# A change to a kernel

A Trainium2 kernel in raw Bass. Each change is traced through the code before it is run; then its result is given, and at the end why.

## The inputs

From the reference program:

~~~python
D_MODEL = 1024
BATCH = 1
SEQ = 512
DEPTH = 1
CHUNK = 64
POOL_WIDTH = 1024
POOL_WINDOWS = (2, 4, 8, 16)
POOL_GROUPS = len(POOL_WINDOWS)
POOL_GROUP_WIDTH = POOL_WIDTH // POOL_GROUPS
HGRN_WIDTH = 1024
HGRN_EXPAND = 128
HGRN_HEADS = HGRN_WIDTH // HGRN_EXPAND
HGRN_HEAD_V = HGRN_WIDTH // HGRN_HEADS
MIX_WIDTH = POOL_WIDTH + HGRN_WIDTH
IN_WIDTH = 2 * POOL_WIDTH + 4 * HGRN_WIDTH
EPS = 1e-6
N_BRANCH = 4
BRANCH_WIDTH = 512
Q_BLOCK = 128
GM_GROUPS = 4
GM_CHUNK = 128
GM_GROUP_DIM = BRANCH_WIDTH // GM_GROUPS
DSA_HEADS = 4
DSA_HEAD_DIM = BRANCH_WIDTH // DSA_HEADS
DSA_LATENT = 128
IDX_HEADS = 4
IDX_DIM = 64
TOPK_MAX = 256
CONV_WIDTH = 3
FOX_HEADS = 4
FOX_HEAD_DIM = BRANCH_WIDTH // FOX_HEADS
W = BRANCH_WIDTH
IN_SPLITS = (
    W, W, W,
    W, DSA_LATENT, IDX_HEADS * IDX_DIM, IDX_DIM, IDX_HEADS, W,
    W, W, W, W,
    W, W, W, FOX_HEADS, W,
    N_BRANCH * D_MODEL,
)
IN_WIDTH_2 = sum(IN_SPLITS)
_drawn_inputs = setup_inputs
def setup_inputs(seed=0):
    out = dict(first_inputs(seed))
    for name, value in second_inputs(seed + 1).items():
        if name != "x":
            out[name + "_2"] = value
    return out
def setup_inputs(seed=0):
    import zlib
    import numpy as np
    out = dict(_drawn_inputs(seed))
    spreads = {}
    factors = {'ada_b': 4.162,
     'pool_scale': 5.148,
     'hgrn_norm_w': 4.024,
     'norm_post_w': 3.37,
     'gm_ln_g_2': 21.889,
     'gm_ln_b_2': 51.127,
     'gm_b_s_2': 10.353,
     'dsa_kv_g_2': 8.0,
     'fox_b_f_2': 29.96}
    for name, (base, spread) in spreads.items():
        noise = np.random.default_rng([zlib.crc32(name.encode()), seed]).standard_normal(out[name].shape)
        drawn = base * np.exp(spread * noise) if base else spread * noise
        out[name] = __import__('jax').numpy.asarray(drawn.astype(out[name].dtype))
    for name, factor in factors.items():
        out[name] = (out[name] * factor).astype(out[name].dtype)
    return out
~~~

## The kernel

This version passes the check below. Parts that the changes do not touch are left out, as marked.

~~~python
import numpy as np
import concourse.bass as bass
from concourse import mybir
from contextlib import ExitStack
P = 128
S = 512
TT = S // P
D = 1024
KT = D // P
HEADS = 8
C = 64
NC = S // C
# ... lines 13 to 22 left out
for kt in range(1, KT):
    FETCH += [("fk", kt)] + [("ada", j) for j in (2 * kt + 2, 2 * kt + 3) if j < 2 * KT]
# ... lines 25 to 38 left out
for j in range(KT):
# ... lines 40 to 42 left out
FETCH += ORDER[KT:]
UNIT = {u: n for n, u in enumerate(ORDER)}
FIRST_PAIR, LAST_PAIR = 2, 2 * KT - 1
# ... lines 46 to 63 left out
BY_ACT = {kt: [0, 1] for kt in range(2, KT)}
# ... lines 65 to 93 left out
def to_split(k):
    if k < KT - 1:
        return [k + 1] if k < KT - 2 else [KT - 1, KT]
    return [KT + 1, KT + 2] if k == KT - 1 else [k + AHEAD] if k + AHEAD < len(USED) else []
# ... lines 98 to 156 left out
def program(nc, dram, out):
    f32, f32r, bf16, i32 = mybir.dt.float32, mybir.dt.float32r, mybir.dt.bfloat16, mybir.dt.int32
    ALU, ACT, AX = mybir.AluOpType, mybir.ActivationFunctionType, mybir.AxisListType
    with ExitStack() as ctx:
        top = [16512]
        def at(name, offset, shape, dt=f32):
            return nc.alloc_sbuf_tensor_at(name, shape, dt, offset=offset)
# ... lines 164 to 169 left out
        ident = fixed("ident", [P, P])
# ... lines 171 to 179 left out
        gate_post = at("gate_post", R_GP, [P, D])
# ... lines 181 to 183 left out
        R_HT = take(32768)
        R_B, R_K, R_Q, R_V, R_MP = (take(16384) for _ in range(5))
        R_G = take(4096)
# ... lines 187 to 190 left out
        silu_c, ss, rstd, mod, scale_a, low_b, one_low, tmp8 = (
# ... lines 192 to 198 left out
            return small[:, _c[0] - n:_c[0]]
        ss_h, rstd_h, ss_kv, rstd_kv, ss_o, rstd_o = (cols(n) for n in (4, 4, 4, 4, 8, 8))
        top_max, top_neg, row_sum, row_inv = cols(32), cols(32), cols(32), cols(32)
        bn, bn_mean, rstd_v, cum_q, idx_w, top8, bf_col, pick_f, forget_tok = (
            cols(n) for n in (24, 8, 4, 16, 16, 8, 1, 8, 16))
        x_in = at("x_in", R_V, [P, TT, D])
# ... lines 205 to 210 stand in the diff
        hT_lo = at("hT_lo", R_HT + 16384, [P, KT, S], f32r)
        junk = at("junk", R_X, [P, D])
        idx = at("idx", R_X + 4096, [P, 2, B], i32)
        later = at("later", R_X + 4608, [P, B])
        forget_g = at("forget_g", R_B, [P, HEADS, S])
        attn = [at("attn0", R_ATT, [P, HEADS // 2, S]), at("attn1", R_B, [P, HEADS // 2, S])]
# ... lines 217 to 221 left out
        values = at("values", R_V, [P, TT, D])
# ... lines 223 to 226 left out
        silu_out = at("silu_out", R_G, [P, 2, S])
        silu_e = at("silu_e", R_0 + 1792, [P, S])
        mix_pool = at("mix_pool", R_MP, [P, KT, S])
# ... lines 230 to 238 left out
        mixp_hi = at("mixp_hi", R_Q, [P, KT, S], f32r)
        mixp_lo = at("mixp_lo", R_MP, [P, KT, S], f32r)
        y_left = at("y_left", R_ATT, [P, TT, S])
        x_again = at("x_again", R_V, [P, TT, D])
        x2_at = at("x2", R_B, [P, TT, D])
        x2 = [x2_at[:, t, :] for t in range(TT)]
        gate_row = at("gate_row", R_HT + 16384, [P, D])
        post_row = at("post_row", R_HT + 20480, [P, D])
        kv_row = at("kv_row", R_H + 8192, [P, P])
        norm_row = at("norm_row", R_H, [P, D])
        x2_normed = at("x2_normed", R_K, [P, TT, D])
        left_squares, y_squares = at("left_squares", R_X, [P, TT, S]), at("y_squares", R_X + 4096, [P, S])
        first_hi, first_lo = at("first_hi", R_G, [P, U], f32r), at("first_lo", R_G + 4096, [P, U], f32r)
        x2_squares = at("x2_squares", R_H + 4096, [P, D])
        M = R_G
# ... lines 254 to 289 left out
        m_full = at("m_full", M, [P, KT, S])
        m_hi, m_lo = at("m_hi", R_K, [P, KT, S], f32r), at("m_lo", R_Q, [P, KT, S], f32r)
        h_squares = at("h_squares", R_MP, [P, TT, S])
        final_row = at("final_row", R_V, [P, D])
# ... lines 294 to 303 left out
        x2_kept = nc.dram_tensor("x2_kept", (S, D), f32, kind="Internal").ap()
        assert M + 33024 <= nc.sbuf_usable_end, (M, nc.sbuf_usable_end)
        acc = [ctx.enter_context(nc.psum_tensor(f"acc{n}", [P, S], f32)) for n in range(4)]
        side = [ctx.enter_context(nc.psum_tensor(f"side{n}", [P, S], f32)) for n in range(4)]
        def sem(name):
            return ctx.enter_context(nc.semaphore(name))
# ... lines 310 to 314 left out
        hi_made, lo_made = sem("hi_made"), sem("lo_made")
        ada_summed, strip_weighed, mod_ready = sem("ada_summed"), sem("strip_weighed"), sem("mod_ready")
        unit_used = sem("unit_used")
        freed = {"act": sem("freed_act"), "dve": sem("freed_dve")}
        act_chain, dve_chain, pool_chain = sem("act_chain"), sem("dve_chain"), sem("pool_chain")
        consts = sem("consts")
        c_exp, lb_exp, lb_diff = sem("c_exp"), sem("lb_exp"), sem("lb_diff")
# ... lines 322 to 327 stand in the diff
        f_made = sem("f_made")
        pad_clear, d_made, d_hi_made, d_lo_made = sem("pad_clear"), sem("d_made"), sem("d_hi_made"), sem("d_lo_made")
        silu_exp, silu_bound, silu_sig = sem("silu_exp"), sem("silu_bound"), sem("silu_sig")
        f_bound, f_sig = sem("f_bound"), sem("f_sig")
        level_x = sem("level_x")
        scores_made, level_copied, outer_copied = sem("scores_made"), sem("level_copied"), sem("outer_copied")
        near_clear, attn_clear = sem("near_clear"), sem("attn_clear")
# ... lines 335 to 397 left out
        def banks_of(p):
            return side if p % 2 == 0 else acc
# ... lines 400 to 407 left out
        def _(sp):
            for kind, j in FETCH:
                if kind == "x":
                    sp.dma_start(x_in[:, j, :], dram["x"][j * P:(j + 1) * P, :]).then_inc(x_here[j], 16)
# ... lines 412 to 427 left out
                if kind == "gate_ada":
                    src = dram["ada_w"][j * P:(j + 1) * P, 2 * D:3 * D]
# ... lines 430 to 440 left out
        def _(pool):
            done = [0]
            def then(ins):
                done[0] += 1
                ins.then_inc(pool_chain, 1)
                pool.wait_ge(pool_chain, done[0])
            then(nc.gpsimd.memset(ident[:, :], 0.0))
            nc.gpsimd.affine_select(out=ident[:, :], in_=ident[:, :], compare_op=ALU.not_equal, fill=1.0, base=0,
# ... lines 449 to 463 left out
            pool.wait_ge(h_lo, KT)
# ... lines 465 to 496 left out
            for half in (slice(0, S), slice(S, D)):
# ... lines 498 to 502 left out
        def _(act):
            done = [0]
            def then(ins):
                done[0] += 1
                ins.then_inc(act_chain, 1)
                act.wait_ge(act_chain, done[0])
            def split_hi(k):
# ... lines 510 to 521 left out
                nc.scalar.activation(split_at(k)[0][:, 0:WIDTH.get(kind, U)], strip_of(k), ACT.Copy).then_inc(hi_made, 1)
            act.preload_act_table_set("natural_log_exp_and_others")
            act.dma_start(par[:, :], dram["par"]).then_inc(par_here, 16)
            act.wait_ge(par_here, 16)
            nc.scalar.activation(tmp8, par[:, PAR["c"]], ACT.Exp, scale=-1.0).then_inc(c_exp, 1)
            def square_x(t):
                act.wait_ge(x_here[t], 16)
# ... lines 529 to 536 stand in the diff
            act.wait_ge(x_squared, 1)
            rstd_of_x(1)
            for t in (2, 3):
                square_x(t)
                rstd_of_x(t)
            def copy_xT(kt):
                act.wait_ge(xT_made, kt) if kt < 7 else act.wait_ge(x7_made, 1)
# ... lines 544 to 551 stand in the diff
                act.wait_ge(xT_copied, XT_COPIES.index(kt) + 1)
                src = hT_full[:, kt, :]
                nc.scalar.activation(hT_hi[:, kt, :], src, ACT.Identity, scale=scale, bias=shift).then_inc(h_hi, 1)
                nc.scalar.activation(hT_full[:, kt, :], src, ACT.Identity, scale=scale, bias=shift).then_inc(h_full, 1)
            def weigh_strips(kt):
                j = 2 * kt
                act.wait_ge(ada_in[j % ADA_RING], 16 * (j // ADA_RING + 1))
                act.wait_ge(mod_summed, kt - 1)
                for strip in BY_ACT[kt]:
                    nc.scalar.activation(ada_acc[:, kt % 2, strip, :], ada_tile(j)[:, strip * 256:(strip + 1) * 256],
                                         ACT.Copy, scale=silu_c[:, strip:strip + 1]).then_inc(strip_weighed, 1)
# ... lines 563 to 567 left out
            nc.scalar.activation(one_low, low_b, ACT.Exp).then_inc(lb_exp, 1)
            def copy_out(dst, result, by, **more):
                nc.scalar.activation(dst, acc[result % 4][:, :], ACT.Copy, **more).then_inc(by, 1)
            def enter_second_block():
                def square_y(t):
                    wait_tile(act, ("wo", 15), t)
                    nc.scalar.activation(y_squares[:, :], acc[(RESULT["wo", 1] + t) % 4][:, :], ACT.Square,
                                         accum_out=ss_y[:, 4 + t:5 + t]).then_inc(y_squared, 1)
                def rstd_of_y(t):
                    act.wait_ge(y_squared, t + 1)
                    then(nc.scalar.activation(rstd_y[:, t:t + 1], ss_y[:, 4 + t:5 + t], ACT.Ln, scale=1.0 / D,
                                              bias=ss_y[:, 8 + t:9 + t]))
                    nc.scalar.activation(rstd_y[:, t:t + 1], rstd_y[:, t:t + 1], ACT.Exp, scale=-0.5).then_inc(y_rstd, 1)
                def rstd_of_x2(t):
                    act.wait_ge(x2_made, t + 1)
                    then(nc.scalar.activation(x2_squares[:, :], x2[t], ACT.Square, accum_out=ss_h[:, t:t + 1]))
                    then(nc.scalar.activation(rstd_h[:, t:t + 1], ss_h[:, t:t + 1], ACT.Ln, scale=1.0 / D, bias=EPS))
                    nc.scalar.activation(rstd_h[:, t:t + 1], rstd_h[:, t:t + 1], ACT.Exp, scale=-0.5).then_inc(x2_rstd, 1)
                def upper_h2(t):
                    for n in (2 * t, 2 * t + 1):
                        act.wait_ge(x2T_made, n + 1)
                        half = n % 2
                        nc.scalar.activation(hT_hi[:, 4 * half:4 * half + 4, t * P:(t + 1) * P],
                                             side[n % 4][:, :].rearrange("p (k s) -> p k s", s=P), ACT.Copy)\
# ... lines 592 to 612 left out
            def side_slot(slot):
                for s in TURN_AT.get(slot, []):
# ... lines 615 to 618 left out
                    nc.scalar.activation(probsT[:, s % 2, 0:w], side[2][:, 0:w], ACT.Copy).then_inc(bank2_read, 1)
                for s in SUM_AT.get(slot, []):
                    if s % 4 == 3:
                        q = s // 4
                        act.wait_ge(summed, s + 1)
                        if s < SPARSE:
                            if q:
                                act.wait_ge(turned, BANK2.index(("up", q - 1)) + 1)
                            nc.scalar.activation(lat_out[:, :], side[3][:, :], ACT.Copy).then_inc(bank3_read, 1)
                        else:
                            tok = slice((q % TT) * P, (q % TT + 1) * P)
                            nc.scalar.activation(y_raw["d"][:, :, tok], side[3][:, :].rearrange("p (h s) -> p h s", s=P),
                                                 ACT.Copy).then_inc(bank3_read, 1)
                if slot in UP_AT:
# ... lines 633 to 635 left out
                    nc.scalar.activation(y_raw["b"][:, :, q * P:(q + 1) * P],
                                         side[2][:, :].rearrange("p (h s) -> p h s", s=P), ACT.Copy).then_inc(bank2_read, 1)
                for s in SCORES_AT.get(slot, []):
# ... lines 639 to 642 left out
                    nc.scalar.activation(probs[:, s % 2, 0:w], side[s % 2][:, 0:w], ACT.Exp, bias=top_neg[:, s:s + 1],
                                         accum_out=row_sum[:, s:s + 1]).then_inc(exp_made, 1)
            def gate_sigmoid(n):
                act.wait_ge(silu_bound, n + 1)
                then(nc.scalar.activation(gate_e(n), gate_e(n), ACT.Ln))
                nc.scalar.activation(gate_e(n), gate_e(n), ACT.Exp, scale=-1.0).then_inc(silu_sig, 1)
            def upper_parts(kind, j, n):
                done_head = n - 2 if n else -1
                if done_head >= 0:
                    act.wait_ge(o_final, done_head + 1)
                    nc.scalar.activation(mixh_hi[done_head], o_sb[:, :], ACT.Copy).then_inc(mixh_hi_made, 1)
                if kind == "gh":
                    act.wait_ge(kT_made, j + 1)
                    wait_freed(act, RESULT["pw", 3] + 1)
                    nc.scalar.activation(mixp_hi[:, j, :], mix_pool[:, j, :], ACT.Copy).then_inc(mixp_hi_made, 1)
            def rstd_of_head(n):
                act.wait_ge(ms_made, n + 1)
                then(nc.scalar.activation(o_sq[:, :], side[3][:, :], ACT.Ln, scale=1.0 / P, bias=EPS))
                nc.scalar.activation(o_sq[:, :], o_sq[:, :], ACT.Exp, scale=-0.5).then_inc(o_rstd, 1)
            def copy_keys(n):
                act.wait_ge(kT_made, n + 1)
                nc.scalar.activation(k_decT[:, :, :], side[0][:, 0:S - P].rearrange("p (t k) -> p t k", t=TT - 1), ACT.Copy)\
# ... lines 665 to 667 left out
            def spread_near(pair):
# ... lines 669 to 671 left out
                for b in range(P // B):
                    nc.scalar.activation(blocks(attn[pair], b, b), near[pair][b * B:(b + 1) * B, :, :], ACT.Copy)
            def copy_outer(m):
                act.wait_ge(scores_made, m + 1)
                pair, l = m // NL, m % NL
                if l == NS:
                    ps = side[LEVEL_BANKS[m][0] % 4]
                    for b in (0, 2):
                        ins = nc.scalar.activation(blocks(attn[pair], b, b + 1),
                                                   ps[b * B:(b + 1) * B, :].rearrange("p (n s) -> p n s", s=B), ACT.Copy)
                    ins.then_inc(outer_copied, 1)
                else:
                    for i, use in enumerate(LEVEL_BANKS[m]):
                        nc.scalar.activation(
                            attn[pair][0:C, 2 * i:2 * i + 2, :].rearrange("p h (t o s) -> p (h t) o s", o=2, s=C)[:, :, 1, :],
                            side[use % 4][0:C, :].rearrange("p (n s) -> p n s", s=C), ACT.Copy).then_inc(outer_copied, 1)
# ... lines 688 to 690 left out
            for k, (kind, j) in enumerate(USED):
                if k + 2 < KT:
# ... lines 693 to 696 left out
                if k + 1 < KT:
# ... lines 698 to 705 left out
                if g is not None:
# ... lines 707 to 709 left out
                    nc.scalar.activation(d_hi[:, :, :], sums[(g + 1) % 2][:, :, 0:S], ACT.Copy).then_inc(d_hi_made, 1)
                for h in GATES_AT.get((kind, j), []):
                    act.wait_ge(f_bound, h + 1)
                    then(nc.scalar.activation(forget_g[:, h, :], forget_g[:, h, :], ACT.Ln))
                    nc.scalar.activation(forget_g[:, h, :], forget_g[:, h, :], ACT.Exp, scale=-1.0).then_inc(f_sig, 1)
# ... lines 715 to 724 left out
                for _ in range(finals_at(k)):
                    act.wait_ge(y_final, finals[0] + 1)
                    name, kt = FINAL[finals[0]]
                    nc.scalar.activation(y_hi[name][:, kt, :], y_tmp[:, :], ACT.Copy).then_inc(y_hi_made, 1)
                    finals[0] += 1
                if (kind, j) not in EARLIER and (kind, j) not in GROUP_ENDS and k >= KT and kind not in ("sa", "br"):
                    act.wait_ge(unit_used, k + 1)
                if (kind, j) == ("fk", KT - 1):
                    for h in range(HEADS - 1):
# ... lines 734 to 737 left out
                        nc.scalar.activation(forget_g[:, h, :], (acc + side)[h][:, :], ACT.Exp, scale=-1.0)\
                            .then_inc(freed["act"] if h < 4 else side_f_read, 1)
                if kind == "f":
                    nc.scalar.activation(forget_g[:, j, :], acc[RESULT[kind, j] % 4][:, :], ACT.Exp, scale=-1.0)\
                        .then_inc(freed["act"], 1)
                if kind == "q":
                    nc.scalar.activation(queries[:, j, :], acc[RESULT[kind, j] % 4][:, :], ACT.Copy)\
                        .then_inc(freed["act"], 1)
                if kind == "u":
                    if j >= 2:
                        act.wait_ge(d_lo_made, j // 2)
                    nc.scalar.activation(u_pad[:, j % 2, 16:], acc[RESULT[kind, j] % 4][:, :], ACT.Copy)\
                        .then_inc(freed["act"], 1)
                if kind in GATES:
                    if gates:
                        wait_freed(act, RESULT[GATE_ORDER[gates - 1]])
                    nc.scalar.activation(gate_e(gates), acc[RESULT[kind, j] % 4][:, :], ACT.Exp, scale=-1.0)\
# ... lines 755 to 765 left out
                if n in range(1, HEADS + 1):
# ... lines 767 to 770 left out
                    nc.scalar.activation(o_sb[:, :], side[3][:, :], ACT.Copy).then_inc(o_squared, 1)
                if (kind, j) == ("wo", 7):
                    for t in range(TT):
                        r = RESULT["wo", 0] + t
                        wait_tile(act, (kind, j), t)
                        nc.scalar.activation(y_left[:, t, :], acc[r % 4][:, :], ACT.Copy).then_inc(freed["act"], 1)
# ... lines 777 to 783 left out
                if (kind, j) == ("bs", 3):
# ... lines 785 to 793 left out
                    nc.scalar.activation(rstd_kv, rstd_kv, ACT.Exp, scale=-0.5).then_inc(lat_rstd, 1)
                if kind == "bq":
                    copy_out(lat_q[:, j, :], r, freed["act"])
                    if j == 0:
                        act.wait_ge(idxT_made, 1)
                        for n, dst in enumerate((latT[:, :], idx_qT[:, 0, :], idx_qT[:, 1, :], idx_kT[:, :])):
                            nc.scalar.activation(dst, side[n][:, :], ACT.Copy).then_inc(idxT_copied, 1)
# ... lines 801 to 814 left out
                if (kind, j) == ("av", 3):
# ... lines 816 to 821 left out
                    nc.scalar.activation(rstd_v, rstd_v, ACT.Exp, scale=-0.5).then_inc(bn_rstd, 1)
# ... lines 823 to 838 left out
                if slot == FORGET_AT:
                    act.wait_ge(fgt_abs, 1)
                    then(nc.scalar.activation(forget[:, 1, :], forget[:, 1, :], ACT.Exp, scale=-1.0))
                    nc.scalar.activation(forget[:, 1, :], forget[:, 1, :], ACT.Ln, bias=1.0).then_inc(fgt_ln, 1)
                    act.wait_ge(fgt_sum, 1)
                    nc.scalar.activation(forget_r[0:4, :], forget[:, 0, :], ACT.Copy, scale=-1.0).then_inc(fgt_hi, 1)
                if kind == "ga":
                    if j >= 2:
                        wait_freed(act, RESULT["br", (j - 2) // 2] + j % 2)
                    nc.scalar.activation(sig[:, j % 2, :], acc[r % 4][:, :], ACT.Sigmoid).then_inc(freed["act"], 1)
                if (kind, j) in (("dq", 2), ("dq", 3)):
                    n = j - 1
                    act.wait_ge(t_step, T_STEP[n, "full"])
                    nc.scalar.activation(t_hi[n][:, :, :], t_full[n][:, :, :], ACT.Copy).then_inc(t_hi_made, 1)
                if (kind, j) == ("ga", 3):
                    act.wait_ge(t_step, T_STEP[4, "full"])
                    nc.scalar.activation(t_hi[4][:, :, :], t_full[4][:, :, :], ACT.Copy).then_inc(t_hi_made, 1)
                    act.wait_ge(t_step, T_STEP[3, "full"])
                    nc.scalar.activation(quarter(hT_hi, 0, 1), t3_full[:, :, :], ACT.Copy).then_inc(t_hi_made, 1)
                p = j - FIRST_PAIR
                if kind == "sa":
# ... lines 860 to 862 left out
                    nc.scalar.activation(gate_a[:, 0:HALF], banks_of(j)[0][:, 0:HALF], ACT.Copy).then_inc(part_kept, 1)
                if kind == "sb":
                    nc.scalar.activation(gate_a[:, HALF:], banks_of(j)[0][:, 0:HALF], ACT.Copy).then_inc(part_kept, 1)
                if kind == "br" and p >= 0:
# ... lines 867 to 869 left out
                    nc.scalar.activation(gate_b[:, :], banks_of(j)[0][:, 0:HALF], ACT.Copy).then_inc(part_kept, 1)
# ... lines 871 to 892 left out
                if (kind, j) == ("w2", 7):
                    act.wait_ge(left_scaled, 1)
                    for t in range(TT):
# ... lines 896 to 898 left out
                        then(nc.scalar.activation(rstd_o[:, t:t + 1], ss_o[:, 4 + t:5 + t], ACT.Ln, scale=1.0 / D,
                                                  bias=rstd_o[:, 4 + t:5 + t]))
# ... lines 901 to 906 left out
        def _(dve):
            done = [0]
            def then(ins):
                done[0] += 1
                ins.then_inc(dve_chain, 1)
                dve.wait_ge(dve_chain, done[0])
            def add_ada(kind, j):
# ... lines 914 to 920 left out
                else:
                    nc.vector.scalar_tensor_tensor(out=gate_post[:, :], in0=raw[:, n % RING, :], scalar=silu_c[:, j:j + 1],
                                                   in1=gate_post[:, :], op0=ALU.mult, op1=ALU.add).then_inc(ada_summed, 1)
# ... lines 924 to 958 left out
            def modulate(kt):
                shift, scale = mod[:, kt:kt + 1], mod[:, 8 + kt:9 + kt]
# ... lines 961 to 965 left out
                nc.vector.scalar_tensor_tensor(out=scale_a[:, kt:kt + 1], in0=scale, scalar=1.0,
                                               in1=par[:, PAR["pre_w"]][:, kt:kt + 1], op0=ALU.add, op1=ALU.mult)\
                    .then_inc(scale_made, 1)
            def lower_h(kt):
                dve.wait_ge(h_full, kt + 1)
                dve.wait_ge(h_hi, kt + 1)
# ... lines 972 to 1007 left out
            def difference(dst, part, hi, lo, hi_less, lo_less):
                then(nc.vector.tensor_tensor(out=dst, in0=hi, in1=hi_less, op=ALU.subtract))
                then(nc.vector.tensor_tensor(out=part, in0=lo, in1=lo_less, op=ALU.subtract))
                nc.vector.tensor_tensor(out=dst, in0=dst, in1=part, op=ALU.add).then_inc(t_step, 1)
            def make_tokens(kind, j):
# ... lines 1013 to 1018 left out
                if (kind, j) == ("dq", 2):
                    dve.wait_ge(t_step, T_STEP[1, "full"])
                    then(nc.vector.tensor_tensor(out=full[2], in0=hi[1, 1], in1=full[1], op=ALU.subtract))
                    nc.vector.tensor_tensor(out=full[2], in0=full[2], in1=lo[1, 1], op=ALU.add).then_inc(t_step, 1)
# ... lines 1023 to 1039 left out
                if (kind, j) == ("br", 1):
                    dve.wait_ge(t_step, T_STEP[3, "full"])
                    dve.wait_ge(t_hi_made, 4)
                    nc.vector.tensor_tensor(out=quarter(hT_lo, 0, 1), in0=t3_full[:, :, :],
                                            in1=quarter(hT_hi, 0, 1).bitcast(f32), op=ALU.subtract).then_inc(t_step, 1)
# ... lines 1045 to 1075 left out
            def window_sums(g):
# ... lines 1077 to 1079 left out
                for r in range(g + 1):
                    dst, shift = sums[r % 2], 1 << r
                    reach += shift
                    then(nc.vector.tensor_tensor(out=dst[:, :, reach:], in0=src[:, :, reach:],
                                                 in1=src[:, :, reach - shift:16 + S - shift], op=ALU.add))
# ... lines 1085 to 1135 left out
            def bound_gate(n):
                dve.wait_ge(silu_exp, n + 1)
                nc.vector.tensor_scalar(gate_e(n), gate_e(n), 1.0, 1.0e19, ALU.add, ALU.min).then_inc(silu_bound, 1)
            def finish_gate(n, result, dst):
                dve.wait_ge(silu_sig, n + 1)
                ins = nc.vector.tensor_tensor(out=dst, in0=acc[result % 4][:, :], in1=gate_e(n), op=ALU.mult)
# ... lines 1142 to 1150 left out
            def chain_states(n):
# ... lines 1152 to 1155 left out
                for c in range(1, TT - 1):
                    ins = nc.vector.scalar_tensor_tensor(
                        out=states[:, c, :], in0=states[:, c - 1, :], scalar=decay[:, n, c - 1:c],
                        in1=side[1][:, c * P:(c + 1) * P], op0=ALU.mult, op1=ALU.add)
# ... lines 1160 to 1190 left out
            def enter_second_block():
                def make_x2(t):
                    r = RESULT["wo", 1] + t
                    dve.wait_ge(y_rstd, t + 1)
                    then(nc.vector.scalar_tensor_tensor(out=x2[t][:, S:D], in0=acc[r % 4][:, :],
                                                        scalar=rstd_y[:, t:t + 1], in1=gate_post[:, S:D],
                                                        op0=ALU.mult, op1=ALU.mult))
                    nc.vector.tensor_tensor(out=x2[t][:, S:D], in0=x2[t][:, S:D], in1=x_again[:, t, S:D], op=ALU.add)\
                        .then_inc(freed["dve"], 1)
                    nc.vector.scalar_tensor_tensor(out=x2[t][:, 0:S], in0=y_left[:, t, :], scalar=rstd_y[:, t:t + 1],
                                                   in1=x_again[:, t, 0:S], op0=ALU.mult, op1=ALU.add).then_inc(x2_made, 1)
# ... lines 1202 to 1207 left out
                def lower_h2(t):
                    for n in (2 * t, 2 * t + 1):
# ... lines 1210 to 1212 left out
                        nc.vector.tensor_tensor(out=hT_lo[tiles], in0=side[n % 4][:, :].rearrange("p (k s) -> p k s", s=P),
                                                in1=hT_hi[tiles].bitcast(f32), op=ALU.subtract).then_inc(h2_made, 1)
# ... lines 1215 to 1230 left out
            def side_slot(slot):
                for s in SCORES_AT.get(slot, []):
# ... lines 1233 to 1238 left out
                    else:
                        cq = cum_q[:, s - SPARSE:s - SPARSE + 1]
                        then(nc.vector.tensor_reduce(out=top_max[:, col], in_=side[s % 2][:, 0:w], axis=AX.X, op=ALU.max))
                        then(nc.vector.tensor_tensor(out=top_max[:, col], in0=top_max[:, col], in1=cq, op=ALU.add))
# ... lines 1243 to 1260 left out
            def make_constants():
                dve.wait_ge(consts, 7)
                nc.vector.tensor_copy(ident16[:, :], ident[:, :])
# ... lines 1264 to 1278 left out
                then(nc.vector.tensor_scalar(one_low, low_b, -1.0, 1.0, ALU.mult, ALU.add))
# ... lines 1280 to 1283 left out
            dve.wait_ge(c_exp, 1)
            then(nc.vector.tensor_scalar(tmp8, tmp8, 1.0, None, ALU.add))
            then(nc.vector.reciprocal(tmp8, tmp8))
            nc.vector.tensor_tensor(out=silu_c, in0=tmp8, in1=par[:, PAR["c"]], op=ALU.mult).then_inc(silu_made, 1)
            dve.wait_ge(silu_made, 1)
            dve.wait_ge(x_here[1], 16)
            nc.vector.tensor_tensor_reduce(out=squares[:, :], in0=x_in[:, 1, :], in1=x_in[:, 1, :], scale=1.0, scalar=0.0,
# ... lines 1291 to 1300 stand in the diff
            split_lo(0)
            sum_modulation(2, 0)
            gates = 0
            finals = [0]
            before = (None, 0)
            for k, (kind, j) in enumerate(USED):
                if k + 1 < KT:
                    modulate(k + 1)
                    if k + 2 < KT:
# ... lines 1310 to 1360 left out
                for h in GATES_AT.get((kind, j), []):
                    dve.wait_ge(f_sig, h + 1)
                    then(nc.vector.tensor_scalar(forget_g[:, h, :], forget_g[:, h, :], one_low[:, h:h + 1],
                                                 low_b[:, h:h + 1], ALU.mult, ALU.add))
                    nc.vector.tensor_scalar(keys[:, h, :], forget_g[:, h, :], -1.0, 1.0, ALU.mult, ALU.add)\
# ... lines 1366 to 1370 left out
                if (kind, j) == ("fk", KT - 2):
                    make_constants()
                for h in range(HEADS - 1) if (kind, j) == ("fk", KT - 1) else [7] if kind == "f" else []:
# ... lines 1374 to 1377 left out
                    nc.vector.tensor_scalar(forget_g[:, h, :], forget_g[:, h, :], 1.0, 1.0e19, ALU.add, ALU.min)\
# ... lines 1379 to 1386 left out
                if kind == "pw":
                    dve.wait_ge(unit_used, k + 1)
                    wait_freed(dve, RESULT["gp", 2 * j + 1])
                    for o in range(2):
                        r = RESULT["pw", j] + o
                        nc.vector.scalar_tensor_tensor(out=mix_pool[:, 2 * j + o, :], in0=acc[r % 4][:, :],
# ... lines 1393 to 1400 left out
                if (kind, j) == ("wo", 10):
                    dve.wait_ge(gate_summed, 2)
                    dve.wait_ge(rows_here, 32)
                    for o in range(2):
                        half = slice(o * S, (o + 1) * S)
                        then(nc.vector.tensor_tensor(out=gate_row[:, half], in0=side[1 + o][:, :], in1=gate_row[:, half],
                                                     op=ALU.add))
# ... lines 1408 to 1410 left out
                    nc.vector.tensor_scalar(ss_y[:, 8:12], ss_y[:, 0:4], 1.0 / D, EPS, ALU.mult, ALU.add)\
# ... lines 1412 to 1431 left out
                if kind == "bq" and j:
                    w = (j + 1) * P
                    for h in range(4):
# ... lines 1435 to 1442 left out
                        else:
                            ins = nc.vector.scalar_tensor_tensor(out=sc, in0=relu[:, n % 2, 0:w], scalar=weight, in1=sc,
                                                                 op0=ALU.mult, op1=ALU.add)
# ... lines 1446 to 1456 left out
                if kind == "au" and j < 2:
                    for t in (2 * j, 2 * j + 1):
# ... lines 1459 to 1461 left out
                        nc.vector.scalar_tensor_tensor(out=v_norm[:, t, :], in0=v_norm[:, t, :],
                                                       scalar=rstd_v[:, t:t + 1], in1=ln_rows[:, 1, :],
                                                       op0=ALU.mult, op1=ALU.add).then_inc(v_made, 1)
                if kind == "cx":
# ... lines 1466 to 1469 left out
                    nc.vector.tensor_tensor(out=conv_in[:, 2:], in0=acc[r % 4][:, :], in1=c_gate[:, :], op=ALU.mult)\
                        .then_inc(freed["dve"], 1)
                slot = k - SLOT0
                if kind == "cx":
# ... lines 1474 to 1477 left out
                    for tap in (1, 2):
                        then(nc.vector.scalar_tensor_tensor(out=conv[:, :], in0=conv_in[:, tap:tap + S],
                                                            scalar=taps[:, 4 * tap + j:4 * tap + j + 1], in1=conv[:, :],
                                                            op0=ALU.mult, op1=ALU.add))
                if kind == "cb":
                    dve.wait_ge(unit_used, k + 1)
                    nc.vector.tensor_tensor(out=y_raw["c"][:, j, :], in0=acc[r % 4][:, :], in1=conv[:, :], op=ALU.mult)\
                        .then_inc(freed["dve"], 1)
                if (kind, j) == ("dv", 3):
                    for t in (2, 3):
                        wait_tile(dve, (kind, j), t)
                        nc.vector.tensor_copy(fox_v[:, t, :], acc[(RESULT["dv", 0] + t) % 4][:, :])\
# ... lines 1490 to 1492 left out
                if slot in MIXED_AT:
# ... lines 1494 to 1496 left out
                    nc.vector.tensor_tensor(out=mixed[:, :].rearrange("p (c t) -> p c t", t=P),
                                            in0=side[g % 2][:, :].rearrange("p (c t) -> p c t", t=P),
                                            in1=mix_b[:, g, :].unsqueeze(1).broadcast_to([P, TT, P]), op=ALU.add)\
# ... lines 1500 to 1502 left out
                if slot == FORGET_AT:
# ... lines 1504 to 1506 left out
                    then(nc.vector.tensor_scalar(forget[:, 0, :], side[0][0:4, :], bf_col[0:4, :], None, ALU.add))
# ... lines 1508 to 1516 left out
                    nc.vector.tensor_tensor_scan(out=forget[:, 0, :], data0=forget[:, 1, :], data1=forget[:, 0, :],
                                                 initial=0.0, op0=ALU.mult, op1=ALU.add).then_inc(fgt_sum, 1)
# ... lines 1519 to 1553 left out
                if (kind, j) == ("w2", 3):
                    for t in range(TT):
# ... lines 1556 to 1558 left out
                        nc.vector.tensor_tensor(out=x2[t][:, 0:S], in0=side[t][:, :], in1=x2[t][:, 0:S],
                                                op=ALU.add).then_inc(freed["dve"], 1)
# ... lines 1561 to 1569 left out
                if (kind, j) == ("w2", 7):
# ... lines 1571 to 1575 left out
                    for t in range(TT):
                        wait_tile(dve, (kind, j), t)
                        nc.vector.tensor_tensor(out=x2[t][:, S:D], in0=acc[t][:, :], in1=x2[t][:, S:D],
                                                op=ALU.add).then_inc(freed["dve"], 1)
# ... lines 1580 to 1583 left out
        def _(pe):
# ... lines 1585 to 1658 left out
            def panel(k, kind, j, early=None, midway=None):
                hi, lo = weights(k)
                ps = bank(RESULT[kind, j])
                for kt in range(KT):
# ... lines 1663 to 1667 left out
                    ins = product(ps[:, :], (hi[:, cols], lo[:, cols]), (hT_hi[:, kt, :], hT_lo[:, kt, :]),
                                  kt == 0, kt == KT - 1)
                ins.then_inc(unit_used, 1)
            def token_units(k, kind, j, source, width, x_ready=None, tile_done=None, early=None):
                per, count = TOKEN_UNITS[kind], TOGETHER.get((kind, j), 1)
                for t in range(TT):
# ... lines 1674 to 1677 left out
                    for i in range(count - 1, -1, -1):
                        hi, lo = weights(k - i, t == 0)
                        first, last = (j - i) % per == 0, (j - i) % per == per - 1
                        if kind == "w2":
# ... lines 1682 to 1688 left out
                            ps = (side if j - i < per else acc)[t]
                        else:
                            ps = bank(r) if first else acc[r % 4]
# ... lines 1692 to 1740 left out
            def transpose_keys(n):
# ... lines 1742 to 1747 left out
                for t in range(TT - 1):
                    ins = nc.tensor.transpose(side[0][:, t * P:(t + 1) * P], keys[:, n, t * P:(t + 1) * P], ident[:, :])
# ... lines 1750 to 1777 left out
            def transpose_x2(t):
                pe.wait_ge(x2_norm_made, t + 1)
                for n in (2 * t, 2 * t + 1):
                    if n >= 4:
                        pe.wait_ge(h2_made, n - 3)
                    for i in range(4):
                        kt = 4 * (n % 2) + i
                        ins = nc.tensor.transpose(side[n % 4][:, i * P:(i + 1) * P], x2_normed[:, t, kt * P:(kt + 1) * P],
                                                  ident[:, :])
# ... lines 1787 to 1791 left out
            def turn(s):
# ... lines 1793 to 1796 left out
                for b in range(s // 4 % TT + 1):
                    ins = nc.tensor.transpose(side[2][:, b * P:(b + 1) * P], probs[:, s % 2, b * P:(b + 1) * P], ident[:, :])
# ... lines 1799 to 1813 left out
            def logits(s):
# ... lines 1815 to 1820 left out
                if s < SPARSE:
# ... lines 1822 to 1826 left out
                    bias = sel_of[q] if q else causal16[:, :]
                    ins = nc.tensor.matmul(ps[:, 0:w], ident16[:, :], bias, start=False, stop=True)
# ... lines 1829 to 1838 left out
            def side_slot(slot):
# ... lines 1840 to 1861 left out
                if slot in MIXED_AT:
# ... lines 1863 to 1865 left out
                    if g >= 2:
                        pe.wait_ge(mixed_read, g - 1)
                    pe.wait_ge(exp_made, 4)
                    for t in range(TT):
                        ins = nc.tensor.matmul(side[g % 2][:, t * P:(t + 1) * P], v_norm[:, t, g * P:(g + 1) * P],
                                               mixT[:, g, :], start=True, stop=True)
# ... lines 1872 to 1877 stand in the diff
                direct, j = BY_PE.get(kt, []), 2 * kt + 1
                if direct:
                    pe.wait_ge(ada_in[j % ADA_RING], 16 * (j // ADA_RING + 1))
                    pe.wait_ge(silu_made, 1)
                if kt:
                    pe.wait_ge(scale_made, kt)
# ... lines 1884 to 1893 left out
            for _ in range(EARLY_WORK):
                nc.tensor.matmul(acc[0][:, 0:P], ident[:, :], ident[:, :], start=True, stop=True)
            for t in range(TT):
                if t == TT - 1:
                    sum_mod(0)
                pe.wait_ge(x_rstd, t + 1)
                for kt in range(KT - 1):
                    ins = turn_tile(t, kt)
                    if t == TT - 1:
                        ins.then_inc(xT_made if kt else x0_made, 1)
            pe.wait_ge(scale_made, 1)
            for t in range(TT):
                ins = turn_tile(t, KT - 1)
            ins.then_inc(x7_made, 1)
            for k, (kind, j) in enumerate(USED):
# ... lines 1909 to 1911 left out
                if kind == "fk":
                    hi, lo = split_at(k)
                    def head_part(h, w, x, start, stop):
                        return nc.tensor.matmul((acc + side)[h][:, :], w[:, h * P:(h + 1) * P], x[:, j, :],
                                                start=start and j == 0, stop=stop and j == KT - 1)
                    def upper(h):
                        return head_part(h, hi, hT_hi, True, False)
                    def lower_x(h):
                        return head_part(h, hi, hT_lo, False, False)
                    def lower_w(h):
                        return head_part(h, lo, hT_hi, False, True)
                    pe.wait_ge(hi_made, k + 1)
                    pe.wait_ge(h_hi, j + 1)
                    if j == 0:
                        pe.wait_ge(h_full, 1)
# ... lines 1927 to 1939 left out
                    else:
                        for h in range(HEADS - 1):
                            upper(h)
                        if j + 1 < KT:
# ... lines 1944 to 1948 left out
                        for h in range(HEADS - 1):
                            ins = lower_w(h)
                            if j == KT - 1 and h < HEADS - 2:
# ... lines 1952 to 1956 left out
                if kind in ("i", "bs", "av", "dv"):
                    token_units(k, kind, j, lambda kt: (hT_hi[:, kt, :], hT_lo[:, kt, :]), SIDE if kind == "bs" else S,
# ... lines 1959 to 1985 left out
                if kind == "wo":
# ... lines 1987 to 1990 left out
                    def mixed_tile(kt, right=j // 8):
                        kt = 2 * wo_pair(8 * right + kt // 2) + kt % 2
                        return (mixp_hi[:, kt, :], mixp_lo[:, kt, :]) if kt < KT else \
                            (mixh_hi[kt - KT], mixh_lo[:, kt - KT, :])
# ... lines 1995 to 2008 left out
                if (kind, j) == ("bq", 0):
                    pe.wait_ge(lat_made, TT)
                    for t in range(TT):
                        for n, src in enumerate((lat[:, t, :], side_tok[:, t, P:2 * P], side_tok[:, t, 2 * P:3 * P],
                                                 key_twice[:, t, :])):
                            ins = nc.tensor.transpose(side[n][:, t * P:(t + 1) * P], src, ident[:, :])
# ... lines 2015 to 2033 left out
                if slot == FORGET_AT:
                    pe.wait_ge(exp_made, SPARSE)
                    for t in range(TT):
                        ins = nc.tensor.transpose(side[0][0:4, t * P:(t + 1) * P], forget_tok[:, 4 * t:4 * t + 4], ident[:, :])
                    ins.then_inc(fgt_made, 1)
                if slot == CUM_AT:
                    pe.wait_ge(fgt_sum, 1)
                    for t in range(TT):
                        ins = nc.tensor.transpose(side[1][:, 4 * t:4 * t + 4], forget[:, 0, t * P:(t + 1) * P],
                                                  ident[0:4, 0:4])
# ... lines 2044 to 2109 left out
~~~

## The check

Each version is built for the chip and then run in the instruction-level simulator with its race detector on. The run must end, and the outputs must be finite and agree with the reference within bounds. A version can fail by a data race, a semaphore race, a deadlock, NaN or inf, wrong values, a read of memory that it has not written, or a refusal by the build. The simulator fills memory that was never written with NaN and refuses most reads of bytes that still belong to an earlier tile.

## Change 1, to the kernel above

~~~diff
--- before.py
+++ after.py
@@ -205,6 +205,7 @@
         ada_raw = [at("ada_raw0", R_K, [P, ADA_RING // 2, U]), at("ada_raw1", R_B, [P, ADA_RING // 2, U])]
         turn_x = at("turn_x", R_H, [P, TT, P])
         squares = at("squares", R_G, [P, D])
+        x_scaled = at("x_scaled", R_G, [P, D])
         ada_acc = at("ada_acc", R_MP, [P, 2, 2, 2 * P])
         hT_full = at("hT_full", R_Q, [P, KT, S])
         hT_hi = at("hT_hi", R_HT, [P, KT, S], f32r)
@@ -322,6 +323,7 @@
         x_rstd, xT_made, xT_copied = sem("x_rstd"), sem("xT_made"), sem("xT_copied")
         mod_summed, h_full, h_hi, h_lo = sem("mod_summed"), sem("h_full"), sem("h_hi"), sem("h_lo")
         x_squared, x0_made, x7_made = sem("x_squared"), sem("x0_made"), sem("x7_made")
+        last_rstd, last_scaled = sem("last_rstd"), sem("last_scaled")
         ada_in = [sem(f"ada_in{n}") for n in range(ADA_RING)]
         silu_made, scale_made = sem("silu_made"), sem("scale_made")
         side_f_read = sem("side_f_read")
@@ -529,8 +531,15 @@
                 then(nc.scalar.activation(junk[:, :], x_in[:, t, :], ACT.Square, accum_out=ss[:, t:t + 1]))
             def rstd_of_x(t):
                 then(nc.scalar.activation(rstd[:, t:t + 1], ss[:, t:t + 1], ACT.Ln, scale=1.0 / D, bias=EPS))
-                then(nc.scalar.activation(rstd[:, t:t + 1], rstd[:, t:t + 1], ACT.Exp, scale=-0.5))
-                nc.scalar.activation(turn_x[:, t, :], ident[:, :], ACT.Copy, scale=rstd[:, t:t + 1]).then_inc(x_rstd, 1)
+                if t < TT - 1:
+                    then(nc.scalar.activation(rstd[:, t:t + 1], rstd[:, t:t + 1], ACT.Exp, scale=-0.5))
+                else:
+                    nc.scalar.activation(rstd[:, t:t + 1], rstd[:, t:t + 1], ACT.Exp, scale=-0.5).then_inc(last_rstd, 1)
+                    act.wait_ge(last_rstd, 1)
+                if t < TT - 1:
+                    nc.scalar.activation(turn_x[:, t, :], ident[:, :], ACT.Copy, scale=rstd[:, t:t + 1]).then_inc(x_rstd, 1)
+                else:
+                    nc.scalar.activation(x_scaled[:, 0:S], x_in[:, t, 0:S], ACT.Copy, scale=rstd[:, t:t + 1]).then_inc(x_rstd, 1)
             act.wait_ge(consts, 2)
             square_x(0)
             rstd_of_x(0)
@@ -544,8 +553,9 @@
                 nc.scalar.activation(hT_full[:, kt, :], (acc + side)[kt][:, :], ACT.Copy).then_inc(xT_copied, 1)
             def modulate_h(kt):
                 if kt == 0:
-                    act.wait_ge(h_full, 1)
-                    nc.scalar.activation(hT_hi[:, 0, :], hT_full[:, 0, :], ACT.Copy).then_inc(h_hi, 1)
+                    act.wait_ge(h_hi, 1)
+                    nc.scalar.activation(hT_full[:, 0, :], acc[0][:, :], ACT.Identity, scale=scale_a[:, 0:1], bias=mod[:, 0:1])\
+                        .then_inc(h_full, 1)
                     return
                 act.wait_ge(scale_made, kt + 1)
                 scale, shift = scale_a[:, kt:kt + 1], mod[:, kt:kt + 1]
@@ -1291,10 +1301,14 @@
                                            op0=ALU.mult, op1=ALU.add, accum_out=ss[:, 1:2]).then_inc(x_squared, 1)
             sum_modulation(0, 0)
             sum_modulation(0, 1)
+            dve.wait_ge(last_rstd, 1)
+            nc.vector.tensor_scalar(x_scaled[:, S:D], x_in[:, TT - 1, S:D], rstd[:, TT - 1:TT], None, ALU.mult)\
+                .then_inc(last_scaled, 1)
             modulate(0)
             dve.wait_ge(scale_made, 1)
             dve.wait_ge(x0_made, 1)
-            nc.vector.tensor_scalar(hT_full[:, 0, :], acc[0][:, :], scale_a[:, 0:1], mod[:, 0:1], ALU.mult, ALU.add)                .then_inc(h_full, 1)
+            nc.vector.tensor_scalar(hT_hi[:, 0, :], acc[0][:, :], scale_a[:, 0:1], mod[:, 0:1], ALU.mult, ALU.add)\
+                .then_inc(h_hi, 1)
             lower_h(0)
             sum_modulation(1, 0)
             sum_modulation(1, 1)
@@ -1872,6 +1886,11 @@
                     ins.then_inc(mixed_made, 1)
             pe.wait_ge(consts, 2)
             def turn_tile(t, kt):
+                if t == TT - 1:
+                    if kt == KT // 2:
+                        pe.wait_ge(last_scaled, 1)
+                    return nc.tensor.transpose((acc + side)[kt][:, t * P:(t + 1) * P], x_scaled[:, kt * P:(kt + 1) * P],
+                                               ident[:, :])
                 return nc.tensor.matmul((acc + side)[kt][:, t * P:(t + 1) * P], x_in[:, t, kt * P:(kt + 1) * P],
                                         turn_x[:, t, :], start=True, stop=True)
             def sum_mod(kt):
~~~

### Trace

1. Hunks in order.
- Buffers: `x_scaled` at `R_G`, [128, 1024] f32, 4096 bytes, the same bytes as `squares`.
- Semaphores: `last_rstd` and `last_scaled` added.
- ACT `rstd_of_x`: for t = 3 the Exp increments `last_rstd` and ACT waits on it. `turn_x[:, 3, :]` is no longer written; `x_scaled[:, 0:512]` is, with the `x_rstd` increment.
- ACT `modulate_h(0)`: waits `h_hi` 1, reads `acc[0]`, writes `hT_full[:, 0, :]`, increments `h_full`.
- DVE: writes `x_scaled[:, 512:1024]`, increments `last_scaled`; then writes `hT_hi[:, 0, :]` from `acc[0]`, increments `h_hi`.
- PE `turn_tile`: t = 3 becomes a transpose of `x_scaled`, with a `last_scaled` wait at kt = 4.

2. Space and overlap. `R_G = take(4096)`, and 1024 × 4 = 4096, so `x_scaled` fills the region exactly. Does the earlier `squares` write collide? DVE's `tensor_tensor_reduce` writes `squares` and increments `x_squared` on completion. ACT executes `act.wait_ge(x_squared, 1)` before `rstd_of_x(1)`, hence well before its `x_scaled` write at t = 3. DVE writes its half after `dve.wait_ge(last_rstd, 1)`, whose increment comes from ACT after that same wait. Both write-after-write pairs are ordered. The halves 0:512 and 512:1024 are disjoint.

3. Later users of `R_G`. The printed ones are `silu_out`, `first_hi` and M, all used with later unit results. Those results come from PE, whose matmuls complete in program order by the Trainium skill's TensorE page, so the t = 3 transposes are already complete. Some buffer definitions are left out (217-221, 223-226, 230-238), and an early Pool clear through one of them cannot be inspected. No printed line puts one at `R_G` in this window.

4. `rstd` for t = 3. Ln goes through `then`, so the Exp reads landed data. The Exp increments `last_rstd`; ACT waits for 1 before using `rstd[:, 3:4]` as a scale, which the VectorE page's warning about same-engine statistics makes necessary. DVE waits for the same value. One incrementer and count 1: neither wait can be met by another increment. `act_chain` counts only calls to `then`, so leaving this Exp out shifts `done[0]` and the semaphore equally.

5. DVE's read of `x_in[:, 3, S:D]`. DVE has no direct wait on `x_here[3]`. `square_x(3)` waits `x_here[t]` for 16, its accumulator feeds Ln, and Ln feeds `last_rstd`; the DMA arrival is therefore ordered transitively. ACT and DVE only read `x_in` here. Operand form: a per-partition f32 scalar with `None` for the second matches the signature of the `bf_col` line, with SBUF input and output starting in the same quadrant.

6. PE loop by hand.
- t = 0: waits `x_rstd` 1, kt = 0..6 use `turn_x[:, 0, :]`. Likewise t = 1, 2.
- t = 3: `sum_mod(0)` first, then `x_rstd` 4. That fourth increment comes from ACT's left-half write. kt = 0..3 read columns 0:512, all ACT's. kt = 4 waits `last_scaled` 1; kt = 4..6 read columns 512:896, DVE's.
- Second loop: kt = 7 for t = 0..2 uses `turn_x`, and t = 3 reads columns 896:1024, whose wait PE already passed at kt = 4.
No tile reads `turn_x[:, 3, :]`, which nobody now writes.

7. Are the values the same? The old product was x_in.T @ (ident × rstd), giving [feature, token] scaled per token. The new form scales rows per token and then transposes: the same matrix. Input, identity and output are all f32 and 128 × 128. A transpose in the same bank as the other token columns might clear written bits, but it clears bits and not data, and each column block is written once with no accumulation; `fk` 0 begins again with `start`.

8. Could the new wait form a cycle? PE at kt = 4 needs `last_scaled`. DVE reaches it after `sum_modulation(0, 0)`, `sum_modulation(0, 1)` and `last_rstd`. PE's part for kt 0, `sum_mod(0)`, was issued before this t = 3 loop. ACT's `last_rstd` needs `x_here[3]` and `x_squared`, the latter incremented earlier by DVE. DVE's `x0_made` wait comes after `last_scaled`, and PE supplies it at kt = 0, before kt = 4. `scale_made` 1 comes from `modulate(0)` after `last_scaled`, and PE asks for it after the loop. The chain has no back edge.

9. `acc[0]` now has two readers. DVE reads after `x0_made`, which PE attaches to t = 3, kt = 0; the remaining transposes go to other banks. ACT reads only after `act.wait_ge(h_hi, 1)`, and that increment belongs to DVE's reading instruction, so the readers do not overlap in the bank, which the PSUM page would call a collision. Does PE overwrite `acc[0]` under ACT? `h_hi` alone would no longer protect this. The `fk` code has `if j == 0: pe.wait_ge(h_full, 1)` before its products, and `h_full` is now incremented by the ACT read. That closes it.

10. `scale_a` and `mod` as seen by ACT. DVE waits `scale_made` 1 and issues the `h_hi` instruction after it; ACT follows `h_hi`. `scale_a[:, 0:1]` is landed. The `mod` sum is in left-out lines, but DVE itself consumes `mod` inside `modulate(0)` and in the `hT_hi` instruction, as before.

11. Semaphore counts. `h_hi`: first increment DVE, the rest ACT. Could ACT's kt = 1 increment meet `h_hi` 1 early? ACT waits for `h_hi` 1 in `modulate_h(0)`, assuming the call order starts at 0 (call sites left out), so its increments follow DVE's. `h_full` is now ACT alone, in queue order. `lower_h(0)` waits both for 1; DVE has incremented `h_hi` before it and ACT then needs nothing further from DVE, so no deadlock.

12. Split accuracy. `hT_hi` is written as f32r by DVE and `hT_full` by ACT's fused multiply-add. The low part is `hT_full` minus `hT_hi`, so a last-bit difference between engines lands in `hT_lo` and the sum still represents h. DVE already writes f32r in `lower_h2`, and a 4-byte PSUM source is legal.

13. Weighing. No fault is found on the printed lines. The riskiest new access is ACT's late read of `acc[0]` against the first `fk` matmul, closed by `pe.wait_ge(h_full, 1)`; next is the reuse of `R_G`, closed by `x_squared` and `last_rstd`. The residual doubt is hidden early users of `R_G` and hidden call order. The forecast is a pass.

Verdict before the run: it passes the check (chance of passing: 87 in 100).

### Result

The version passed the check. It also gave the right result on a Trainium2 chip.

## Why change 1 passed

A near version failed with a data race:

~~~text
PsumBankConflict: PSUM bank conflict (core 0): Activation READ(acc0) and the earlier DVE READ(acc0) both use PSUM bank 0, partitions 0-31, and nothing orders them: the earlier instruction is DVE instruction #20 and engine Activation is only synchronized with DVE instructions through #19.
[cut]
~~~

From that version to this one:

~~~diff
--- before.py
+++ after.py
@@ -206,5 +206,5 @@
         turn_x = at("turn_x", R_H, [P, TT, P])
         squares = at("squares", R_G, [P, D])
-        x_scaled = at("x_scaled", R_HT + 16384, [P, D])
+        x_scaled = at("x_scaled", R_G, [P, D])
         ada_acc = at("ada_acc", R_MP, [P, 2, 2, 2 * P])
         hT_full = at("hT_full", R_Q, [P, KT, S])
@@ -554,8 +554,7 @@
             def modulate_h(kt):
                 if kt == 0:
-                    act.wait_ge(scale_made, 1)
-                    act.wait_ge(x0_made, 1)
-                    nc.scalar.activation(hT_hi[:, 0, :], acc[0][:, :], ACT.Identity, scale=scale_a[:, 0:1], bias=mod[:, 0:1])\
-                        .then_inc(h_hi, 1)
+                    act.wait_ge(h_hi, 1)
+                    nc.scalar.activation(hT_full[:, 0, :], acc[0][:, :], ACT.Identity, scale=scale_a[:, 0:1], bias=mod[:, 0:1])\
+                        .then_inc(h_full, 1)
                     return
                 act.wait_ge(scale_made, kt + 1)
@@ -1309,5 +1308,6 @@
             dve.wait_ge(scale_made, 1)
             dve.wait_ge(x0_made, 1)
-            nc.vector.tensor_scalar(hT_full[:, 0, :], acc[0][:, :], scale_a[:, 0:1], mod[:, 0:1], ALU.mult, ALU.add)                .then_inc(h_full, 1)
+            nc.vector.tensor_scalar(hT_hi[:, 0, :], acc[0][:, :], scale_a[:, 0:1], mod[:, 0:1], ALU.mult, ALU.add)\
+                .then_inc(h_hi, 1)
             lower_h(0)
             sum_modulation(1, 0)
~~~

The easiest place to break is PSUM bank 0, because `acc[0]` now has two readers, DVE for `hT_hi[:, 0, :]` and ACT for `hT_full[:, 0, :]`. The Trainium skill's page on PSUM says that two engines on one bank and quadrant collide even when both only read. The checker's message applies the same rule.

In the near version ACT waited on `scale_made` 1 and `x0_made` 1, and DVE waited on the same two values before its own read of `acc[0]`. Those waits put both reads after the producers and neither read after the other. The message names ACT READ(acc0) against DVE instruction #20, with ACT synchronized only through #19. #20 is likely the `tensor_scalar` into `hT_full`, and #19 likely the `scale_made` producer.

Here `act.wait_ge(h_hi, 1)` waits on the increment carried by DVE's reading instruction, so ACT reads only after that read is complete. The outputs were also swapped: DVE now makes the upper part and ACT the full value. The order of the two reads comes from the wait, not from the swap. PE's overwrite in `fk` 0 is held by `pe.wait_ge(h_full, 1)`, which ACT's read now meets.

The left and right halves of `x_scaled` are covered by `x_rstd` 4 and `last_scaled` 1 before the transposes that read them.

The trace in hindsight. Step 9 decided it: it ordered the two readers of `acc[0]` through `h_hi` and closed PE's overwrite with `h_full`. Step 13 ranks ACT's read against the first `fk` matmul as the riskiest, while the near version's run failed on the reader pair that step 9 had also closed. Step 3 rested on left-out lines: "all used with later unit results" is not shown for `first_hi`. Step 11 assumed that `modulate_h` is called with 0 first, and step 10 left the sum into `mod` unseen. The pass settles, for the checker, the doubts about early users of `R_G` and about call order; the chip run shows only that the result was right there.

To carry over. When a change gives a PSUM bank a second reading engine, check that one reader's engine is synchronized with the other engine's instructions through its reading instruction, as here by a wait on the semaphore which that instruction increments, since shared waits on the producers do not order the two. Then check that the bank's next writer waits for the later reader.
